# A change to a kernel

A Trainium2 kernel in Tile. Each change is traced through the code before it is run; then its result is given, and at the end why.

## The inputs

From the reference program:

~~~python
D_MODEL = 1024
BATCH = 1
SEQ = 256
DEPTH = 1
ATT_HEADS = 8
ATT_HEAD_DIM = 128
ATT_WIDTH = ATT_HEADS * ATT_HEAD_DIM
MOBA_BLOCK = 256
MOBA_TOPK = 3
Q_CHUNK = 128
ROPE_THETA = 500000.0
ROPE_DIM = ATT_HEAD_DIM // 4
GDN_HEADS = 8
GDN_KDIM = 128
GDN_VDIM = 128
GDN_KWIDTH = GDN_HEADS * GDN_KDIM
GDN_VWIDTH = GDN_HEADS * GDN_VDIM
CONV_WIDTH = 4
GDN_CHUNK = 64
EPS = 1e-6
NEG = -1e30
IN_SPLITS = [ATT_WIDTH, ATT_WIDTH, ATT_WIDTH, ATT_WIDTH,
             GDN_KWIDTH, GDN_KWIDTH, GDN_VWIDTH, GDN_VWIDTH,
             GDN_HEADS, GDN_HEADS,
             D_MODEL, D_MODEL]
IN_COLS = int(sum(IN_SPLITS))
IN_OFFSETS = [int(o) for o in np.cumsum(IN_SPLITS)[:-1]]
PLE_DIM = 256
MLA_HEADS = 8
MLA_NOPE_DIM = 64
MLA_ROPE_DIM = 32
MLA_V_DIM = 64
Q_LORA_RANK = 384
KV_LORA_RANK = 256
SB_HEADS = 8
SB_HEAD_DIM = 64
MLA_WIDTH = MLA_HEADS * MLA_V_DIM
SB_WIDTH = SB_HEADS * SB_HEAD_DIM
MIX_WIDTH = MLA_WIDTH + SB_WIDTH
ROPE_THETA_2 = 10000.0
Q_BLOCK = 128
def setup_inputs(seed=0):
    out = dict(first_inputs(seed))
    for name, value in second_inputs(seed + 1).items():
        if name != "x":
            out[name + "_2"] = value
    return out
def setup_inputs(seed=0):
    import zlib
    import numpy as np
    out = dict(_drawn_inputs(seed))
    spreads = {}
    factors = {'b_router_2': 2.797, 'b_gu_2': 8.0, 'b_dn_2': 8.0, 'g_ple_2': 22.497}
    for name, (base, spread) in spreads.items():
        noise = np.random.default_rng([zlib.crc32(name.encode()), seed]).standard_normal(out[name].shape)
        drawn = base * np.exp(spread * noise) if base else spread * noise
        out[name] = __import__('jax').numpy.asarray(drawn.astype(out[name].dtype))
    for name, factor in factors.items():
        out[name] = (out[name] * factor).astype(out[name].dtype)
    return out
~~~

## The kernel

This version passes the check below. Parts that the changes do not touch are left out, as marked.

~~~python
from contextlib import ExitStack
import concourse.bass as bass
import concourse.tile as tile
from concourse import mybir
from concourse._compat import with_exitstack
F32 = mybir.dt.float32
F32R = mybir.dt.float32r
I32 = mybir.dt.int32
U32 = mybir.dt.uint32
AF = mybir.ActivationFunctionType
ALU = mybir.AluOpType
AX = mybir.AxisListType
P = 128
S = 256
D = 1024
NEG = -1e30
# ... lines 17 to 46 left out
    off, at = {}, 0
# ... lines 48 to 54 left out
def tile_net(ctx: ExitStack, tc: tile.TileContext, a: dict, dbg=None):
    nc = tc.nc
    V, A, G, T, SY = nc.vector, nc.scalar, nc.gpsimd, nc.tensor, nc.sync
    dbg = dbg or {}
    cst = ctx.enter_context(tc.tile_pool(name="cst", bufs=1))
    st = ctx.enter_context(tc.tile_pool(name="st", bufs=1))
    sm = ctx.enter_context(tc.tile_pool(name="sm", bufs=4))
# ... lines 62 to 71 left out
    ident = cc("ident")
    RAW, HL = 3, 2
    raws = [(st, RAW)]
    parts = [(st, HL)]
# ... lines 76 to 83 left out
        raw = pool.tile([P, 2048], F32, name="raw", bufs=nb)
        SY.dma_start(raw[:, :kc * n].rearrange("p (k n) -> p k n", k=kc), src.rearrange("(k p) n -> p k n", p=P))
        return raw
    def piece(src, kc, n, raw=None):
# ... lines 88 to 101 left out
    def proj_rows(pp, w, W, xh, xl, evac, raw=(), wide=2, name="pm"):
# ... lines 103 to 125 left out
    def proj_tok_g(pp, w, xh, xl, nk, n, evac, raw=None):
        ps = [pp.tile([P, 512], F32, name="pm") for _ in range(2)]
        step = min(nk, 2048 // n)
        for k0 in range(0, nk, step):
            kc = min(step, nk - k0)
            hi, lo = piece(w[k0 * P:(k0 + kc) * P], kc, n, raw and raw[k0 // step])
            for t in range(2):
                ts = slice(t * P, (t + 1) * P)
                for k in range(kc):
# ... lines 135 to 137 left out
                    T.matmul(ps[t][:, :n], xl[:, k0 + k, ts], hi[:, k], start=False, stop=last)
# ... lines 139 to 142 left out
    def proj_tok_first(pp, w, xh, xl, n, evac, between, raw=(None, None)):
        step = 2048 // n
        pcs = [piece(w[k0 * P:min(k0 + step, 8) * P], min(step, 8 - k0), n, raw[k0 // step]) for k0 in (0, step)]
        for t in range(2):
            ts = slice(t * P, (t + 1) * P)
            ps = pp.tile([P, 512], F32, name="pm")
            for k in range(8):
                hi, lo = (x_[:, k % step] for x_ in pcs[k // step])
                T.matmul(ps[:, :n], xh[:, k, ts], hi, start=k == 0, stop=False)
                T.matmul(ps[:, :n], xh[:, k, ts], lo, start=False, stop=False)
                T.matmul(ps[:, :n], xl[:, k, ts], hi, start=False, stop=k == 7)
# ... lines 154 to 156 left out
    def proj_T_g(pp, w, xh, xl, nk, evac, raw=None):
        ps = [pp.tile([P, 512], F32, name="pm") for _ in range(2)]
        for k0 in range(0, nk, 4):
            hi, lo = piece(w[k0 * P:(k0 + 4) * P], 4, 512, raw and raw[k0 // 4])
            for b in range(2):
                for j in range(2):
                    ns = slice((2 * b + j) * P, (2 * b + j + 1) * P)
                    o = ps[b][:, j * 256:(j + 1) * 256]
                    for k in range(4):
                        first = k0 + k == 0 and j == 0
                        last = k0 + k == nk - 1 and j == 1
                        T.matmul(o, hi[:, k, ns], xh[:, k0 + k], start=first, stop=False)
                        T.matmul(o, hi[:, k, ns], xl[:, k0 + k], start=False, stop=False)
                        T.matmul(o, lo[:, k, ns], xh[:, k0 + k], start=False, stop=last)
                    yield 1.3
        for b in range(2):
            evac(b, ps[b].rearrange("p (j t) -> p j t", j=2))
        yield 0.0
# ... lines 175 to 179 left out
    def proj_T(*x):
        drain(proj_T_g(*x))
    def together(fill, gens, per=2.5):
        gens = list(gens)
        while True:
            alive = []
            for g in gens:
                for r in g:
                    alive.append(g)
# ... lines 189 to 191 left out
            while fill is not None and (t < per or not gens):
# ... lines 193 to 197 left out
                else:
                    gens.append(r)
            if fill is None and not gens:
                return
    class Pool:
        def __init__(self, pool, **bufs):
            self.pool, self.bufs = pool, bufs
        def tile(self, shape, dt, name):
            return self.pool.tile(shape, dt, name=name, bufs=self.bufs[name])
    class Pair:
        def __init__(self, w):
            self.t = [w.tile([P, 4, S], F32R, name="w4") for _ in range(2)]
        def __getitem__(self, key):
            _, c, sl = key if len(key) == 3 else (*key, slice(None))
            return self.t[c // 4][:, c % 4, sl]
        def part(self, c0, n, sl=slice(None)):
# ... lines 214 to 220 left out
    def rsqrt(ss, n, scale, eps, name):
        t = sm.tile([P, 16], F32, name="rs_t")
        r = sm.tile([P, 16], F32, name=name)
        V.tensor_scalar(t[:, :n], ss, scale, eps, ALU.mult, ALU.add)
        G.tensor_tensor(r[:, :n], t[:, :n], cc("nhalf")[:, :n], ALU.pow)
        return r
    def transpose(out, in_):
        k = in_.shape[0]
        T.transpose(out, in_, ident[:k, :k])
    def bc(ap, n):
        return ap[:, :, None].broadcast_to([ap.shape[0], ap.shape[1], n])
    def bm(ap, n):
        return ap[:, None, :].broadcast_to([ap.shape[0], n, ap.shape[1]])
    def split(hi, lo, src):
        A.copy(hi, src)
# ... lines 236 to 245 left out
    def norm_T(wk, pm, x, gname, xh, xl, tiles=(0, 1)):
        for t in tiles:
# ... lines 248 to 252 left out
            for b in range(2):
                ps = pm.tile([P, 4, P], F32, name="pm")
                for j in range(4):
                    transpose(ps[:, j], u[:, (4 * b + j) * P:(4 * b + j + 1) * P])
                uT = wk.tile([P, 4, P], F32, name="w2")
                V.tensor_tensor(uT, ps, bc(vecs(gname, 4 * b, 4), P), ALU.mult)
                ts = slice(t * P, (t + 1) * P)
                split(xh.part(4 * b, 4, ts), xl.part(4 * b, 4, ts), uT)
    def softmax_T(wk, pm, heads, qT, kT, scale, normalise, res):
# ... lines 262 to 264 left out
        for t in range(2):
# ... lines 266 to 270 left out
            for b in range(t + 1):
                ps = pm.tile([P, per, kn], F32, name="pm")
# ... lines 273 to 275 left out
                V.tensor_tensor(pr[:, b * per:(b + 1) * per, :kn], ps, bm(cc("cneg")[:, 256 - kn:], per), ALU.add)
            yield 0.0
            V.tensor_reduce(mx, pr[:, :, :kn], AX.X, ALU.max)
            V.tensor_scalar(mx, mx, -scale, None, ALU.mult)
            for j in range(4):
                A.activation(pr[:, j, :kn], pr[:, j, :kn], AF.Exp, bias=mx[:, j:j + 1], scale=scale,
# ... lines 282 to 287 left out
        dst = [wk.tile([P, 4, P], F32, name="w2") for _ in range(3)]
        for i, (pr, k0) in enumerate(((p0, 0), (p1, 0), (p1, P))):
            ps = pm.tile([P, 4, P], F32, name="pm")
            for j in range(4):
                transpose(ps[:, j], pr[:, j, k0:k0 + P])
            A.copy(dst[i], ps)
            PT.append(dst[i])
            yield 0.0
        res.append((PT, rsum))
    def rope(wk, dst, src, cos2, sin2, nh):
        t1 = wk.pool.tile([P, 8, 32], F32, name="rp1", bufs=2)[:, :nh]
        t2 = wk.pool.tile([P, 8, 32], F32, name="rp2", bufs=2)[:, :nh]
        V.tensor_tensor(t1, src, bm(cos2, nh), ALU.mult)
        V.tensor_tensor(t2[:, :, 0:16], src[:, :, 16:32], bm(sin2[:, 0:16], nh), ALU.mult)
        V.tensor_tensor(t2[:, :, 16:32], src[:, :, 0:16], bm(sin2[:, 16:32], nh), ALU.mult)
        V.tensor_tensor(dst, t1, t2, ALU.add)
    keep = Pool(ctx.enter_context(tc.tile_pool(name="keep", bufs=1)), w4=4)
    cp = ctx.enter_context(ExitStack())
    pp = cp.enter_context(tc.tile_pool(name="pp", bufs=4, space=bass.MemoryType.PSUM))
    with ExitStack() as c1:
        wk = c1.enter_context(tc.tile_pool(name="wk", bufs=1))
        pm = c1.enter_context(tc.tile_pool(name="ps", bufs=4, space=bass.MemoryType.PSUM))
        NB = {"w4": 18, "w2": 16, "w1": 4}
# ... lines 311 to 313 left out
        ps = pm.tile([P, P], F32, name="pm")
        transpose(ps[:, :8], v0)
        V.tensor_copy(vT[:, :8], ps[:, :8])
        xh = Pair(w)
        xl = Pair(w)
        norm_T(w, pm, x, "pre_norm_w", xh, xl)
        ctab.append(wk.tile([P, cuts[3] - cuts[2]], F32, name="C2"))
        for i in (2, 1):
            SY.dma_start(ctab[i], a["const"][:, cuts[i]:cuts[i + 1]])
        uinc, ustr, lstr, ones = (cc(k) for k in ("uinc", "ustr", "lstr", "ones"))
# ... lines 324 to 327 left out
        at = 0
# ... lines 329 to 334 left out
        ps = pm.tile([P, P], F32, name="pm")
# ... lines 336 to 343 left out
        def angles():
# ... lines 345 to 350 left out
            V.tensor_tensor(ang, bc(posf, 16), bm(cc("inv2"), 2), ALU.mult)
# ... lines 352 to 358 left out
            V.tensor_scalar(kk, kk, MAGIC, None, ALU.subtract)
# ... lines 360 to 380 left out
        def decays():
            hi, lo = piece(w_in[:, 8192:8208], 8, 16)
            ps = pp.tile([16, 256], F32, name="pm")
            for k in range(8):
                T.matmul(ps, hi[:, k], xh[:, k], start=k == 0, stop=False)
                T.matmul(ps, hi[:, k], xl[:, k], start=False, stop=False)
                T.matmul(ps, lo[:, k], xh[:, k], start=False, stop=k == 7)
                yield 0.4
            bt = w.tile([P, 256], F32, name="w1")
            A.copy(bt[:16], ps)
            yield 1.0
            ps = pm.tile([P, 2, 16], F32, name="pm")
            for t in range(2):
                transpose(ps[:, t], bt[:16, t * P:(t + 1) * P])
            A.activation(bet, ps[:, :, 0:8], AF.Tanh, scale=0.5)
            V.tensor_tensor(gg, ps[:, :, 8:16], bm(dtb, 2), ALU.add)
# ... lines 397 to 400 left out
            sp = sm.tile([P, 2, 8], F32, name="sp")
            A.activation(sp, gg, AF.Abs)
            A.activation(sp, sp, AF.Exp, scale=-1.0)
            A.activation(sp, sp, AF.Ln, bias=1.0)
            V.scalar_tensor_tensor(gg, gg, 0.0, sp, ALU.max, ALU.add)
            V.scalar_tensor_tensor(gg, gg, -1.0, bm(ea, 2), ALU.mult, ALU.mult)
            yield 1.0
            ps = pm.tile([P, 4, 8], F32, name="pm")
# ... lines 409 to 414 left out
            V.tensor_tensor(kdf, ps[:, 2], Gc, ALU.subtract)
# ... lines 416 to 418 left out
        def conv_half(hh, res):
            for i in range(3):
                cv = w.tile([P, 4, S], F32, name="w4")
                def ev(b, ps, i=i, cv=cv):
                    xpad = wk.tile([P, 2, 260], F32, name="xpad", bufs=2)
                    V.memset(xpad[:, :, 0:3], 0.0)
                    A.copy(xpad[:, :, 3:259], ps)
# ... lines 426 to 433 left out
                    th = w.tile([P, 2, S], F32, name="w2")
                    A.activation(th, o, AF.Tanh, scale=0.5)
                    V.scalar_tensor_tensor(o, th, 1.0, o, ALU.add, ALU.mult)
                base = 4096 + i * 1024 + hh * 512
                yield from proj_T_g(pp, w_in[:, base:base + 512], xh, xl, 8, ev, first if hh == i == 0 else None)
                res.append(cv)
                if hh == i == 0:
                    yield from decays()
# ... lines 442 to 444 left out
            ps = pm.tile([P, 4, P], F32, name="pm")
# ... lines 446 to 450 left out
        def gdn_half(hh, cq, ck, cv):
            hs = slice(hh * 4, hh * 4 + 4)
            KQ = [w.tile([P, 4, 2, P], F32, name="w4") for _ in range(2)]
            KT = w.tile([P, 4, S], F32, name="w4")
            vb = w.tile([P, 2, 4, P], F32, name="w4")
            kdec = w.tile([P, 4, P], F32, name="w2")
            MT, QK, TT, Ts = [], [], [], []
            for t in range(2):
                ts = slice(t * P, (t + 1) * P)
                dm = w.tile([P, 4, P], F32, name="w2")
                gl = w.tile([P, 4, P], F32, name="w2")
                for j in range(4):
                    A.activation(gl[:, j], lstr, AF.Copy, scale=gg[:, t, hh * 4 + j:hh * 4 + j + 1])
                ps = heads4(lambda j: gl[:, j], lambda j: uinc)
                A.activation(dm, ps, AF.Exp)
                V.tensor_tensor(dm, dm, bm(uinc, 4), ALU.mult)
                yield 0.0
                tk = {}
                for nm, src, sc in (("q", cq, P ** -0.5), ("k", ck, None)):
                    dst = tk[nm] = w.tile([P, 4, P], F32, name="w2")
                    ps = four(lambda j, o: transpose(o, src[:, j, ts]))
                    sq = w.tile([P, 4, P], F32, name="w2")
# ... lines 473 to 480 left out
                kb = w.tile([P, 4, P], F32, name="w2")
                V.tensor_tensor(kb, tk["k"], bc(bet[:, t, hs], P), ALU.mult)
                if t == 0:
                    V.tensor_tensor(kdec, tk["k"], bc(kdf[:, hs], P), ALU.mult)
                ps = four(lambda j, o: transpose(o, cv[:, j, ts]))
                V.tensor_tensor(vb[:, t], ps, bc(hbet[:, t, hs], P), ALU.mult)
                yield 0.0
                for src, dst in ((tk["k"], KT[:, :, ts]), (kb, KQ[t][:, :, 0]), (tk["q"], KQ[t][:, :, 1])):
                    ps = four(lambda j, o: transpose(o, src[:, j]))
                    A.copy(dst, ps)
# ... lines 491 to 493 left out
                    ps = pm.tile([P, 2, 2, P], F32, name="pm")
# ... lines 495 to 498 left out
                MT.append(mq[:, :, 0])
                QK.append(mq[:, :, 1])
                tt = w.tile([P, 4, P], F32, name="w2")
                V.tensor_tensor(tt, MT[t], bm(cc("nm1t"), 4), ALU.mult)
                V.tensor_tensor(tt, tt, bm(ident, 4), ALU.add)
                yield 0.0
                ps = four(lambda j, o: transpose(o, tt[:, j]))
                tn = w.tile([P, 4, P], F32, name="w2")
                A.copy(tn, ps)
                TT.append(tt)
                Ts.append(tn)
                yield 0.0
            for li, s in enumerate(LEVELS):
                ev = [Ts[t].rearrange("p h (b o s) -> p h b o s", o=2, s=s)[:, :, :, 0] for t in range(2)]
                ys, pss = [], []
                for t in range(2):
                    ps = pm.tile([P, 4, 64], F32, name="pm")
                    for j in range(4):
                        T.matmul(ps[:, j], MT[t][:, j], ev[t][:, j], start=True, stop=True)
                    y = w.tile([P, 4, 64], F32, name="w1")
                    V.tensor_tensor(y, ps, bm(cc("levels")[:, li * 64:(li + 1) * 64], 4), ALU.mult)
                    ys.append(y)
                yield 0.0
                if s == 64:
                    for t in range(2):
                        ps = pm.tile([P, 4, 64], F32, name="pm")
                        for j in range(4):
                            T.matmul(ps[:64, j], ys[t][:, j], TT[t][:, j, 64:], start=True, stop=True)
                        V.tensor_tensor(TT[t][:64, :, 64:], TT[t][:64, :, 64:], ps[:64], ALU.subtract)
                    break
                for t in range(2):
                    ps = pm.tile([P, 4, 64], F32, name="pm")
                    for j in range(4):
                        T.matmul(ps[:, j], TT[t][:, j], ys[t][:, j], start=True, stop=True)
                    V.tensor_tensor(ev[t], ev[t], ps.rearrange("p h (b s) -> p h b s", s=s), ALU.subtract)
                yield 0.0
                for t in range(2):
                    ps = four(lambda j, o: transpose(o, Ts[t][:, j]))
                    tt = w.tile([P, 4, P], F32, name="w2")
                    A.copy(tt, ps)
                    TT[t] = tt
                yield 0.0
            vn = [w.tile([P, 4, P], F32, name="w2") for _ in range(2)]
            st_ = w.tile([P, 4, P], F32, name="w2")
            ps = heads4(lambda j: TT[0][:, j], lambda j: vb[:, 0, j])
            A.copy(vn[0], ps)
            yield 0.0
            ps = heads4(lambda j: kdec[:, j], lambda j: vn[0][:, j])
            A.copy(st_, ps)
# ... lines 548 to 550 left out
            A.copy(o[:, 0], ps)
            ps = heads4(lambda j: KQ[1][:, j, 0], lambda j: st_[:, j])
            R = w.tile([P, 4, P], F32, name="w2")
# ... lines 554 to 558 left out
            A.copy(vn[1], ps)
            ps = heads4(lambda j: KQ[1][:, j, 1], lambda j: st_[:, j])
            V.tensor_tensor(o[:, 1], ps, bc(expG[:, 1, hs], P), ALU.mult)
# ... lines 562 to 565 left out
            oT = w.tile([P, 4, S], F32, name="w4")
            oTb[hh] = oT
            for t in range(2):
                sq = w.tile([P, 4, P], F32, name="w2")
# ... lines 570 to 576 left out
                A.activation(oT[:, :, t * P:(t + 1) * P], ps, AF.Copy, scale=gdnw)
            yield 0.0
        oTa = [None, None]
        def attn_proj(hh, tok):
            for i, nm in enumerate("qkv"):
                z = w.tile([P, 2, 4, P], F32, name="w4")
                def ev(t, ps, z=z, nm=nm):
                    p3 = ps.rearrange("p (h d) -> p h d", h=4)
                    A.copy(z[:, t], p3)
# ... lines 586 to 589 left out
                yield from proj_tok_g(pp, w_in[:, base:base + 512], xh, xl, 8, 512, ev)
                tok[nm] = z
        def attn_half(hh, tok):
            qk = {}
            for nm in "qk":
                d = w.tile([P, 4, S], F32, name="w4")
                for t in range(2):
                    ps = four(lambda j, o: transpose(o, tok[nm][:, t, j]))
                    A.copy(d[:, :, t * P:(t + 1) * P], ps)
# ... lines 599 to 601 left out
            yield from softmax_T(w, pm, range(4), lambda h: qk["q"][:, h], lambda h: qk["k"][:, h], P ** -0.5, True, res)
            PT, _ = res[0]
            oT = w.tile([P, 4, S], F32, name="w4")
# ... lines 605 to 607 left out
            A.activation(oT[:, :, 0:P], ps, AF.Copy, scale=0.5)
            yield 0.0
            ps = pm.tile([P, 4, P], F32, name="pm")
# ... lines 611 to 613 left out
            A.activation(oT[:, :, P:], ps, AF.Copy, scale=0.5)
            yield 0.0
        def z_half(base, hh, res):
            sz = w.tile([P, 4, S], F32, name="w4")
            def ev(b, ps):
                th = w.tile([P, 2, S], F32, name="w2")
                A.activation(th, ps, AF.Tanh, scale=0.5)
                V.scalar_tensor_tensor(sz[:, 2 * b:2 * b + 2], th, 1.0, ps, ALU.add, ALU.mult)
            yield from proj_T_g(pp, w_in[:, base + hh * 512:base + hh * 512 + 512], xh, xl, 8, ev)
            res.append(sz)
        def gate_half(br, hh, res):
            gt = w.tile([P, 4, S], F32, name="w4")
            def ev(b, ps):
                A.activation(gt[:, 2 * b:2 * b + 2], ps, AF.Tanh, scale=0.5)
            base = 8208 + br * 1024 + hh * 512
            yield from proj_T_g(pp, w_in[:, base:base + 512], xh, xl, 8, ev)
            res.append(gt)
        sza, szb, gates = [], [], []
        def fill():
            c0, c1_, t0, t1 = [], [], {}, {}
            yield from conv_half(0, c0)
            yield gdn_half(0, *c0)
            yield from attn_proj(0, t0)
            yield from conv_half(1, c1_)
            yield gdn_half(1, *c1_)
            yield attn_half(0, t0)
            yield from attn_proj(1, t1)
            yield attn_half(1, t1)
            for hh in range(2):
                yield from z_half(3072, hh, sza)
            for hh in range(2):
                yield from gate_half(0, hh, gates)
            for hh in range(2):
                yield from z_half(7168, hh, szb)
            for hh in range(2):
                yield from gate_half(1, hh, gates)
# ... lines 650 to 653 left out
        mg = [w.tile([P, 4, S], F32, name="w4") for _ in range(2)]
        for br, (sz, wn) in enumerate(((sza, "w_branch_a"), (szb, "w_branch_b"))):
# ... lines 656 to 659 left out
            for hh in range(2):
# ... lines 661 to 668 left out
                proj_T(pp, a[wn][0][:, hh * 512:hh * 512 + 512], oh, ol, 8, ev)
        mh = Pair(w)
        ml = Pair(w)
        for hh in range(2):
            h_ = mh.part(hh * 4, 4)
            A.activation(h_, mg[hh], AF.Copy, scale=0.5)
            V.scalar_tensor_tensor(ml.part(hh * 4, 4), mg[hh], 0.5, h_.bitcast(F32), ALU.mult, ALU.subtract)
# ... lines 676 to 679 left out
        def ev(t, nh, ps):
            o = oo[t][:, nh * 512:nh * 512 + 512]
            A.copy(o, ps)
            j = w.tile([P, 512], F32, name="w2")
# ... lines 684 to 691 left out
            if t == 0:
                norm_T(w, pm, hres, "g_attn_2", xh, xl, (0,))
        xh = Pair(keep)
        xl = Pair(keep)
        proj_rows(pp, w, a["w_out"][0], mh, ml, ev)
# ... lines 697 to 699 left out
        w_in2 = a["w_in_2"][0]
# ... lines 701 to 710 left out
        def latent(src, n, c0_, gname):
            for t in range(2):
                ts = slice(t * P, (t + 1) * P)
# ... lines 714 to 716 left out
                sq = w.tile([P, 512], F32, name="w2")
# ... lines 718 to 723 left out
                ps = pm.tile([P, 4, P], F32, name="pm")
                for j in range(m):
                    transpose(ps[:, j], sq[:, j * P:(j + 1) * P])
                uT = w.tile([P, 4, P], F32, name="w2")
                V.tensor_tensor(uT[:, :m], ps[:, :m], bc(vecs(gname, 0, m), P), ALU.mult)
                split(lh.part(c0_, m, ts), ll.part(c0_, m, ts), uT[:, :m])
                yield 0.0
        def lora(g):
            def ev(t, ps):
                p3 = ps.rearrange("p (h d) -> p h d", h=4)
                q3 = qtok[t][:, 4 * g:4 * g + 4]
                A.copy(q3[:, :, 0:64], p3[:, :, 0:64])
                rope(w, q3[:, :, 64:96], p3[:, :, 64:96], c2f[:, t], s2f[:, t], 4)
            yield from proj_tok_g(pp, a["w_uq_2"][0][:, g * 384:(g + 1) * 384], lh, ll, 3, 384, ev)
            def ev2(t, ps):
                p3 = ps.rearrange("p (h d) -> p h d", h=4)
                A.copy(ktok[t][:, 4 * g:4 * g + 4, 0:64], p3[:, :, 0:64])
                A.copy(vm[:, t, 4 * g:4 * g + 4], p3[:, :, 64:128])
            yield from proj_tok_g(pp, a["w_ukv_2"][0][:, g * 512:(g + 1) * 512], View(lh, 4), View(ll, 4), 2, 512, ev2)
        def mla(g):
            qT = w.tile([P, 4, S], F32, name="w4")
            kT = w.tile([P, 4, S], F32, name="w4")
            for src, dst in ((qtok, qT), (ktok, kT)):
                for t in range(2):
                    ps = pm.tile([P, 4, P], F32, name="pm")
                    for j in range(4):
                        transpose(ps[:96, j], src[t][:, 4 * g + j])
                    A.copy(dst[:96, :, t * P:(t + 1) * P], ps[:96])
                yield 0.0
            res = []
            yield from softmax_T(w, pm, range(4), lambda h: qT[:96, h], lambda h: kT[:96, h], 96 ** -0.5, False, res)
            PT, rsum = res[0]
            for t in range(2):
                ps = pm.tile([P, 4, 64], F32, name="pm")
                for j in range(4):
                    for kt in range(t + 1):
                        T.matmul(ps[:, j], PT[t + kt][:, j], vm[:, kt, 4 * g + j], start=kt == 0, stop=kt == t)
                V.tensor_tensor(om[:, t, 4 * g:4 * g + 4], ps, bc(rsum[:, t], 64), ALU.mult)
# ... lines 762 to 796 stand in the diff
                for j in range(2):
                    T.matmul(ps[:, j], lstr, sp0[:, 2 * b + j], start=True, stop=False)
                    T.matmul(ps[:, j, P:], ones, sp1[:, 2 * b + j], start=False, stop=True)
                V.tensor_tensor(ls0[:, 2 * b:2 * b + 2], ls0[:, 2 * b:2 * b + 2], ps, ALU.subtract)
                yield 0.0
            ps = pm.tile([P, 4, P], F32, name="pm")
            T.matmul(ps, lstr, sp1, start=True, stop=True)
# ... lines 804 to 811 stand in the diff
                for j in range(4):
                    hs = slice((4 * g + j) * 64, (4 * g + j) * 64 + 64)
                    i = 2 * (j % 2) + j // 2
                    T.matmul(ps[:, j], ls0[:, i, t * P:(t + 1) * P], vs[:, 0, hs], start=True, stop=t == 0)
                    if t:
# ... lines 817 to 823 stand in the diff
            sq = w.tile([P, 512], F32, name="w2")
            ss = sm.tile([P, 1], F32, name="n_ss")
            A.activation(sq, sf, AF.Square, accum_out=ss)
            r = rsqrt(ss, 1, 1.0 / 512, EPS, "n_r")
            V.tensor_scalar(sq, sf, r[:, :1], None, ALU.mult)
            ps = pm.tile([P, 4, P], F32, name="pm")
            for j in range(4):
                transpose(ps[:, j], sq[:, j * P:(j + 1) * P])
            uT = w.tile([P, 4, P], F32, name="w2")
            V.tensor_tensor(uT, ps, bc(vecs(gname, 0, 4), P), ALU.mult)
            mh, ml = turned
            split(mh.part(c0_, 4, ts), ml.part(c0_, 4, ts), uT)
        def out_part(t, nh, hi, lo, c0_):
            ts = slice(t * P, (t + 1) * P)
            mh, ml = turned
            ps = acc[2 * t + nh]
            for k in range(4):
                T.matmul(ps, mh[:, c0_ + k, ts], hi[:, k], start=c0_ + k == 0, stop=False)
                T.matmul(ps, mh[:, c0_ + k, ts], lo[:, k], start=False, stop=False)
                T.matmul(ps, ml[:, c0_ + k, ts], hi[:, k], start=False, stop=c0_ + k == 7)
        def out_first():
            while len(ready) < 2:
                yield 0.0
            turned.extend(Pair(keep) for _ in range(2))
# ... lines 848 to 853 stand in the diff
                for t in range(2):
                    out_part(t, nh, hi, lo, 0)
                    yield 0.0
        def fill2():
            proj_tok_first(pp, w_in2[:, 0:384], xh, xl, 384, lambda t, ps: A.copy(cq[:, t], ps),
                           lambda: norm_T(w, pm, hres, "g_attn_2", xh, xl, (1,)))
# ... lines 860 to 869 stand in the diff
            yield from lora(1)
            yield mla(1)
            yield from proj_tok_g(pp, w_in2[:, 1696:2208], xh, xl, 8, 512, lambda t, ps: A.copy(vs[:, t], ps))
            wo.extend(rows_piece(a["w_o_2"][0], i) for i in (0, 2, 1, 3))
            yield out_first()
            yield stick(0, qsT, ksT, vs)
            yield stick(1, qsT, ksT, vs)
        together(fill2(), [])
        for t in range(2):
            out_T(osb, t, 4, "g_out_sb_2")
        count[0] = RAW
    RAW2 = 4
    LEAD = 2
    raw2 = ctx.enter_context(tc.tile_pool(name="raw2", bufs=1))
    raws.append((raw2, RAW2))
    parts.append((raw2, 2))
    NE = 32
    NJ = 15
    wgu = a["w_gu_2"].rearrange("o e d f -> (o e d) f")
    wdn = a["w_dn_2"].rearrange("o e d f -> (o e d) f")
    def pieces(places):
        for i in range(len(places) + 1):
            if i < len(places):
                r = places[i]["row"]()
                for k in range(8):
                    yield wgu[bass.ds(r + k * P, P)], 1, 2 * D
            if i:
                r = places[i - 1]["row"]()
                for q in range(4):
                    yield wdn[bass.ds(r + q * 2 * P, 2 * P)], 2, D
    def ahead(order, n, pool=None):
        return [(load(src, kc, m, pool), kc, m) for src, kc, m in (next(order) for _ in range(n))]
    def in_register(ap):
        r = []
        def row():
            if not r:
                r.append(nc.values_load(ap, engines=[mybir.EngineType.SP], min_val=0, max_val=NE - 1) * D)
            return r[0]
        return row
    with ExitStack() as c3:
        kp = c3.enter_context(tc.tile_pool(name="kp", bufs=1))
# ... lines 911 to 937 left out
        with ExitStack() as c4:
# ... lines 939 to 948 left out
            ones, ustr = sums[:, 0], sums[:, 1]
# ... lines 950 to 954 left out
            ready = ahead(order, RAW + RAW2)
# ... lines 956 to 959 left out
            def turn(t, b):
                hs = slice(b * 512, b * 512 + 512)
                V.tensor_tensor(us[t][:, hs], hres[:, t, hs], gmo[:, hs], ALU.mult)
                ps = pm.tile([P, 4, P], F32, name="pm")
                for j in range(4):
                    transpose(ps[:, j], us[t][:, (4 * b + j) * P:(4 * b + j + 1) * P])
                A.copy(uTs[t][:, 4 * b:4 * b + 4], ps)
                sq = wk.tile([P, 512], F32, name="sq")
                A.activation(sq, hres[:, t, hs], AF.Square, accum_out=ssq[:, t, b:b + 1])
                if b:
                    s1 = sm.tile([P, 1], F32, name="po_s1")
                    V.tensor_tensor(s1, ssq[:, t, 0:1], ssq[:, t, 1:2], ALU.add)
                    rr.append(rsqrt(s1, 1, 1.0 / D, EPS, "n_r"))
            def choose(t):
                lg = lgs[t]
                ps = pm.tile([P, NE], F32, name="pm")
# ... lines 976 to 986 left out
            for g in range(4):
                ps = pm.tile([P, P], F32, name="pm")
                transpose(ps, brs[g])
                A.copy(bguT[:, g * 8:(g + 1) * 8].rearrange("p e c -> p (e c)"), ps)
            count[1] = HL
            rest = [piece(None, 4, 512, w_) for w_ in wo[2:]]
            for t in range(2):
                for nh in range(2):
                    out_part(t, nh, *rest[nh], 4)
                    o = hres[:, t, nh * 512:nh * 512 + 512]
                    V.tensor_tensor(o, o, acc[2 * t + nh], ALU.add)
# ... lines 998 to 1003 left out
            ps = pm.tile([P, 3, NE], F32, name="pm")
            T.matmul(ps[:, 0], ustr, sel[:, 0], start=True, stop=True)
            T.matmul(ps[:, 1], ones, sel[:, 0], start=True, stop=False)
            T.matmul(ps[:, 1], ustr, sel[:, 1], start=False, stop=True)
# ... lines 1008 to 1012 left out
            for t in range(2):
                uh.append(keep.tile([P, D], F32R, name="w4"))
                ul.append(keep.tile([P, D], F32R, name="w4"))
                A.activation(uh[t], us[t], AF.Copy, scale=rr[t][:, :1])
                V.scalar_tensor_tensor(ul[t], us[t], rr[t][:, :1], uh[t].bitcast(F32), ALU.mult, ALU.subtract)
# ... lines 1018 to 1029 left out
        def changes():
            w1 = lambda nm: kp.tile([P, NE], F32, name=nm)
            most, mi, mf = kp.tile([P, 8], F32, name="most"), kp.tile([P, 8], U32, name="mi"), kp.tile([P, 1], F32, name="mf")
            x, n0 = w1("x"), w1("n0")
# ... lines 1034 to 1046 left out
            for src, dst, own in ((vm_, vp, vo), (gate, gp, None)):
                x2 = kp.tile([P, 2, NE], F32, name="x2")
                V.tensor_tensor(x2, src, bm(o0, 2), ALU.mult)
                e = kp.tile([P, 2], F32, name="e", bufs=2)
                V.tensor_reduce(e, x2, AX.X, ALU.add)
                V.tensor_tensor(dst, src, bm(n0, 2), ALU.mult)
# ... lines 1053 to 1062 left out
            V.tensor_tensor(x3, bc(o0, 16), bm(bguT[:, DBL], NE), ALU.mult)
# ... lines 1064 to 1067 left out
        def overflow():
# ... lines 1069 to 1072 left out
            V.tensor_tensor(ov, ov, st0, ALU.subtract)
# ... lines 1074 to 1082 left out
            V.tensor_tensor(st0, ce, ov, ALU.subtract)
# ... lines 1084 to 1087 left out
        pm = c3.enter_context(tc.tile_pool(name="pm4", bufs=4, space=bass.MemoryType.PSUM))
        def gather(bs):
# ... lines 1090 to 1098 left out
            for b in range(4):
                ps = pm.tile([P, 2, 2, 2, 64], F32, name="pm")
                for c_ in range(2):
                    ds_ = slice((2 * b + c_) * P, (2 * b + c_ + 1) * P)
# ... lines 1103 to 1105 left out
                if len(bs) < nb:
                    A.copy(xs[:, 2 * b:2 * b + 2], ps)
                else:
                    for i in range(nb):
                        A.copy(xs[:, 2 * b:2 * b + 2, i], ps[:, :, :, i])
                yield
        def scatter_rows(b):
            dg = wk.tile([P, 2, 2, 64], F32, name="dg", bufs=1)
            for t in range(2):
                for i, v in enumerate(b["v"]):
                    n = 3 - len(b["v"])
                    V.tensor_scalar(dg[:, t, i:i + n], bm(iota, n), v(t), b["g"](t), ALU.is_equal, ALU.mult)
            yield
            ps = pm.tile([P, 2, P], F32, name="pm")
# ... lines 1120 to 1122 left out
            A.copy(dgT, ps)
            b["dg"] = dgT
            yield
        def activation(b):
            n = len(b["v"])
            m = 8 // n
            for z in range(n):
                gl = []
                for i in range(2):
                    ps = pm.tile([P, m, 64 * n], F32, name="pm")
                    for c_ in range(m):
                        h = b["hs"][i][:, (z * m + c_) * P:(z * m + c_ + 1) * P]
                        if n == 1:
                            T.matmul(ps[:, c_], h, cc("fold"), start=True, stop=True)
                        else:
                            transpose(ps[:, c_], h)
                    g = wk.tile([P, m, 64 * n], F32, name="sw", bufs=3)
                    V.tensor_tensor(g, ps, bc(b["bias"]()[:, i * 8 + z * m:i * 8 + z * m + m], 64 * n), ALU.add)
                    if i:
                        V.tensor_scalar(g, g, 7.0, -7.0, ALU.min, ALU.max)
                    else:
                        V.tensor_scalar(g, g, 7.0, None, ALU.min)
                        A.activation(g, g, AF.Silu, scale=1.702)
                    gl.append(g)
                    yield
                g, l = gl
                V.scalar_tensor_tensor(g, l, 1.0, g, ALU.add, ALU.mult)
                act = wk.tile([P, m, 2, 64 * n], F32R, name="act", bufs=2)
                A.activation(act[:, :, 0], g, AF.Copy, scale=1 / 1.702)
                V.scalar_tensor_tensor(act[:, :, 1], g, 1 / 1.702, act[:, :, 0].bitcast(F32), ALU.mult, ALU.subtract)
                b["act"].append(act)
                yield
        def combine(bs):
            ys, dgs = [b["y"] for b in bs], [b["dg"] for b in bs]
            for t in range(2):
                for nh in range(2):
                    ns = slice(nh * 512, nh * 512 + 512)
                    ps = pm.tile([P, 512], F32, name="pm")
# ... lines 1161 to 1168 left out
            ps = pm.tile([P, 16], F32, name="pm")
# ... lines 1170 to 1173 left out
        def run(places, order, ready, more=None):
            pairs = []
            for p in places:
                if pairs and sum(len(b["v"]) for b in pairs[-1] + [p]) <= 2:
                    pairs[-1].append(p)
                else:
                    pairs.append([p])
# ... lines 1181 to 1183 left out
            def nxt():
                while len(staged) <= LEAD and left[0]:
                    left[0] -= 1
                    if not ready:
                        ready.extend(ahead(order, 1))
                    raw, kc, m = ready.pop(0)
                    staged.append(piece(None, kc, m, raw))
                return staged.pop(0)
            def parts_of(x):
                if x.shape[-1] == 64:
# ... lines 1194 to 1200 left out
            def chore():
                while chores:
# ... lines 1203 to 1207 left out
            def flush():
                while chores:
# ... lines 1210 to 1213 left out
            chores.append(scatter_rows(places[0]))
            done = []
            for i in range(n + 1):
                if i < n:
# ... lines 1218 to 1221 left out
                    for k in range(8):
# ... lines 1223 to 1226 left out
                        for q in range(4):
                            product(hp[q], x, ws, 0, slice(q * 512, q * 512 + 512), k == 0, k == 7)
# ... lines 1229 to 1231 left out
                    b["hs"] = [wk.tile([P, D], F32, name="hs", bufs=2) for _ in range(2)]
                    for j in range(4):
                        A.copy(b["hs"][j // 2][:, j % 2 * 512:j % 2 * 512 + 512], hp[j])
                    chores.append(activation(b))
                if i:
                    b = places[i - 1]
                    if i == n:
                        while len(b["act"]) < len(b["v"]):
                            chore()
                    yp = [pm.tile([P, 512], F32, name="pm") for _ in range(2)]
                    for q in range(4):
                        ws = nxt()
                        for k in range(2):
# ... lines 1245 to 1247 left out
                            for n_ in range(2):
                                product(yp[n_], aw, ws, k, slice(n_ * 512, n_ * 512 + 512), q + k == 0, q == 3 and k == 1)
# ... lines 1250 to 1252 left out
                    for n_ in range(2):
                        A.copy(b["y"][:, n_ * 512:n_ * 512 + 512], yp[n_])
                    done.append(b)
                if i + 1 < n:
                    chores.append(scatter_rows(places[i + 1]))
                if len(done) == 2 or done and i >= n - 1:
                    chores.append(combine(done))
                    done = []
                for p in pairs[1:]:
                    j = places.index(p[0])
                    if i == max(0, j - (3 if j < DBL else 2)):
                        chores.append(gather(p))
                if more and i in more:
                    chores.append(more[i]())
            flush()
        def biases():
# ... lines 1269 to 1271 left out
            ps = pm.tile([P, 2, P], F32, name="pm")
# ... lines 1273 to 1275 left out
            for t in range(2):
                for nh in range(2):
                    ns = slice(nh * 512, nh * 512 + 512)
                    ps = pm.tile([P, 512], F32, name="pm")
# ... lines 1280 to 1282 left out
        def further():
            both = raws[:], parts[:]
            raws[:], parts[:] = raws[:1], parts[1:]
            count[:] = [0, 0]
            nov = nc.values_load(novi[0:1, 0:1], min_val=0, max_val=NJ)
            with tc.If(nov > 0):
                with tc.For_i(0, nov) as jv:
# ... lines 1290 to 1298 left out
                    V.tensor_scalar(x1, st0, jf, -64.0, ALU.subtract, ALU.mult)
# ... lines 1300 to 1311 left out
                    V.tensor_scalar(cur[:, 0], cur[:, 0], bs[:, 0:1], None, ALU.subtract)
# ... lines 1313 to 1317 left out
            raws[:], parts[:] = both
# ... lines 1319 to 1321 left out
        def embed():
# ... lines 1323 to 1325 left out
            ps = pm.tile([P, 2, 2, P], F32, name="pm")
# ... lines 1327 to 1329 left out
            pT = wk.tile([P, 2, S], F32, name="sw", bufs=3)
# ... lines 1331 to 1333 left out
            pv.append(wk.tile([P, 2, D], F32, name="xs", bufs=2))
            for t in range(2):
                for nh in range(2):
                    ps = pm.tile([P, 512], F32, name="pm")
                    for k in range(2):
                        T.matmul(ps, pT[:, k, t * P:(t + 1) * P], w_[:, k, nh * 512:nh * 512 + 512], start=k == 0, stop=k == 1)
                    A.copy(pv[0][:, t, nh * 512:nh * 512 + 512], ps)
                    yield
        run(places, order, ready, {-1: [gates(), changes(), overflow()], 2: biases, NE - 2: embed})
# ... lines 1343 to 1351 left out
        xh = Pair(keep)
        xl = Pair(keep)
# ... lines 1354 to 1359 left out
        for t in range(2):
            ts = slice(t * P, (t + 1) * P)
            for b in range(2):
                ps = pm.tile([P, 4, P], F32, name="pm")
# ... lines 1364 to 1367 left out
                split(xh.part(4 * b, 4, ts), xl.part(4 * b, 4, ts), uT)
# ... lines 1369 to 1371 left out
            rr.append(total(t))
        ssq = sm.tile([P, 2, 2], F32, name="po_ss")
        def ev(t, nh, ps):
            ns = slice(nh * 512, nh * 512 + 512)
            o = hres[:, t, ns]
            sg = wk.tile([P, 512], F32, name="sw", bufs=3)
            A.activation(sg, ps, AF.Sigmoid, scale=rr[t][:, :1])
# ... lines 1379 to 1388 left out
        class Rest:
            names = ["hs", "hs", "y", "y"]
            def tile(self, shape, dt, name):
                return wk.tile(shape, dt, name=self.names.pop(), bufs=2)
        proj_rows(ph, Rest(), a["w_ple_gate_2"][0], xh, xl, ev, gate_w, 3, "ph")
# ... lines 1394 to 1397 left out
def kernel(**inputs):
    import numpy as np
    import concourse.bacc as bacc
    from concourse.bass_utils import run_bass_kernel_spmd
    nc = bacc.Bacc("TRN2", target_bir_lowering=False, num_devices=1)
    arrays, aps = {}, {}
    for name in _INS + ["const"]:
        v = np.ascontiguousarray(_CARR if name == "const" else inputs[name])
        arrays[f"in_{name}_dram"] = v
        aps[name] = nc.dram_tensor(f"in_{name}_dram", v.shape, mybir.dt.from_np(v.dtype), kind="ExternalInput").ap()
    aps["out"] = nc.dram_tensor("out_0_dram", (1, S, D), F32, kind="ExternalOutput").ap()
# ... lines 1409 to 1412 left out
~~~

## The check

Each version is built for the chip and then run in the instruction-level simulator with its race detector on. The run must end, and the outputs must be finite and agree with the reference within bounds. A version can fail by a data race, a semaphore race, a deadlock, NaN or inf, wrong values, a read of memory that it has not written, or a refusal by the build. The simulator fills memory that was never written with NaN and refuses most reads of bytes that still belong to an earlier tile. Tile gives a tile its slot at its first write; tiles of one tag take their slots in the order in which the code first writes them, while other ready work may be reordered; a deadlock over slots is found when the kernel is built.

## Change 1, to the kernel above

~~~diff
--- before.py
+++ after.py
@@ -762,35 +762,35 @@
                 yield 0.0
             ready.append(g)
         SC = 64 ** -0.5
+        uneg = w.tile([P, P], F32, name="w1")
         def stick(g, qsT, ksT, vs):
             sp0 = w.tile([P, 4, S], F32, name="w4")
             sp1 = w.tile([P, 4, P], F32, name="w2")
             ls0 = w.tile([P, 4, S], F32, name="w4")
             ls1 = w.tile([P, 4, P], F32, name="w2")
-            parts = []
+            zs = []
             for par in range(2):
                 rs = slice(64 * par, 64 * par + 64)
-                z0 = pm.tile([P, 2, S], F32, name="pm")
-                z1 = pm.tile([P, 2, P], F32, name="pm")
+                hs = slice(2 * par, 2 * par + 2)
+                z0 = pp.tile([P, 512], F32, name="pm").rearrange("p (i q) -> p i q", i=2)
+                z1 = pp.tile([P, 512], F32, name="pm")[:, :2 * P].rearrange("p (i q) -> p i q", i=2)
                 for i in range(2):
-                    T.matmul(z0[:, i], ksT[rs, 2 * g + i, 0:P], qsT[rs, 2 * g + i], start=True, stop=True)
-                    T.matmul(z1[:, i], ksT[rs, 2 * g + i, P:], qsT[rs, 2 * g + i, P:], start=True, stop=True)
-                hs = slice(2 * par, 2 * par + 2)
+                    T.matmul(z0[:, i], ksT[rs, 2 * g + i, 0:P], qsT[rs, 2 * g + i], start=True, stop=False)
+                    T.matmul(z1[:, i], ksT[rs, 2 * g + i, P:], qsT[rs, 2 * g + i, P:], start=True, stop=False)
+                for i in range(2):
+                    T.matmul(z0[:, i, 0:P], ident, uneg, start=False, stop=True)
+                    T.matmul(z1[:, i], ident, uneg, start=False, stop=True)
                 for z, sp, ls in ((z0, sp0[:, hs], ls0[:, hs]), (z1, sp1[:, hs], ls1[:, hs])):
-                    A.activation(ls, z, AF.Abs, scale=SC)
+                    A.activation(ls, z, AF.Abs)
                     A.activation(ls, ls, AF.Exp, scale=-1.0)
-                    V.tensor_scalar(sp, z, SC, 0.0, ALU.mult, ALU.max)
-                    zz = w.tile([P, 2, S], F32, name="w2")[:, :, :z.shape[2]]
-                    V.tensor_scalar(zz, z, SC, 0.0, ALU.mult, ALU.min)
-                    parts.append((sp, ls, zz))
+                    zs.append((z, sp, ls))
                 yield 0.0
             for ls in (ls0, ls1):
                 A.activation(ls, ls, AF.Ln, bias=1.0)
-            for sp, ls, zz in parts:
-                V.tensor_tensor(sp, sp, ls, ALU.add)
-                V.tensor_tensor(ls, zz, ls, ALU.subtract)
-            V.tensor_tensor(sp0[:, :, 0:P], sp0[:, :, 0:P], bm(ustr, 4), ALU.mult)
-            V.tensor_tensor(sp1, sp1, bm(ustr, 4), ALU.mult)
+            for z, sp, ls in zs:
+                V.scalar_tensor_tensor(sp, z, 0.0, ls, ALU.max, ALU.add)
+                V.scalar_tensor_tensor(ls, z, 0.0, ls, ALU.min, ALU.subtract)
+            free.append(g)
             yield 0.0
             for b in range(2):
                 ps = pm.tile([P, 2, S], F32, name="pm")
@@ -804,8 +804,6 @@
             V.tensor_tensor(ls1, ls1, ps, ALU.subtract)
             A.activation(ls0, ls0, AF.Exp)
             A.activation(ls1, ls1, AF.Exp)
-            V.tensor_tensor(ls0[:, :, 0:P], ls0[:, :, 0:P], bm(ustr, 4), ALU.mult)
-            V.tensor_tensor(ls1, ls1, bm(ustr, 4), ALU.mult)
             yield 0.0
             for t in range(2):
                 ps = pm.tile([P, 4, 64], F32, name="pm")
@@ -817,7 +815,7 @@
                         T.matmul(ps[:, j], ls1[:, i], vs[:, 1, hs], start=False, stop=True)
                 A.copy(osb[:, t, 4 * g:4 * g + 4], ps)
                 yield 0.0
-        wo, acc, turned, ready = [], [], [], []
+        wo, acc, turned, ready, free = [], [], [], [], []
         def out_T(src, t, c0_, gname):
             ts = slice(t * P, (t + 1) * P)
             sf = src[:, t].rearrange("p h d -> p (h d)")
@@ -848,6 +846,8 @@
             for t in range(2):
                 out_T(om, t, 0, "g_out_mla_2")
                 yield 0.0
+            while len(free) < 2:
+                yield 0.0
             acc.extend(pp.tile([P, 512], F32, name="pm") for _ in range(4))
             for nh in range(2):
                 hi, lo = piece(None, 4, 512, wo[nh])
@@ -860,10 +860,11 @@
             yield latent(cq, 384, 0, "g_cq_2")
             yield from proj_tok_g(pp, w_in2[:, 384:672], xh, xl, 8, 288, lambda t, ps: A.copy(ckv[:, t], ps))
             yield latent(ckv, 256, 4, "g_ckv_2")
+            V.tensor_scalar(uneg, ustr, -1.0, -NEG, ALU.add, ALU.mult)
             qsT = w.tile([P, 4, S], F32, name="w4")
             ksT = w.tile([P, 4, S], F32, name="w4")
             vs = w.tile([P, 2, 512], F32, name="w4")
-            yield from proj_T_g(pp, w_in2[:, 672:1184], xh, xl, 8, lambda b, ps: A.copy(qsT[:, 2 * b:2 * b + 2], ps))
+            yield from proj_T_g(pp, w_in2[:, 672:1184], xh, xl, 8, lambda b, ps: A.activation(qsT[:, 2 * b:2 * b + 2], ps, AF.Copy, scale=SC))
             yield from lora(0)
             yield mla(0)
             yield from proj_T_g(pp, w_in2[:, 1184:1696], xh, xl, 8, lambda b, ps: A.copy(ksT[:, 2 * b:2 * b + 2], ps))
~~~

### Trace

**Step 1. Hunks in order.**
- `uneg` is a new SBUF tile, tag `w1`, [128,128] F32.
- `stick`: z0 and z1 move from PSUM tag `pm` of pool `pm` to tag `pm` of pool `pp`. The matmuls by `ident` and `uneg` are added. The scale SC, `zz`, the eager clamps and the two `ustr` multiplies go. z is now read after Ln, and `free.append(g)` is new.
- The multiplies of ls0 and ls1 by `ustr` after the last Exp go.
- `free` is a new Python list.
- `out_first` waits for `len(free) == 2` before it makes `acc` (four `pp` tiles).
- `fill2` writes `uneg` and evacuates qsT with scale SC.

**Step 2. Value of `uneg`.** `V.tensor_scalar(uneg, ustr, -1.0, -NEG, ALU.add, ALU.mult)` gives (1-1)·1e30 = 0 where `ustr` is 1 and (0-1)·1e30 = -1e30 elsewhere. It is written in `fill2` before either stick is yielded, so the read in `T.matmul(z0[:, i, 0:P], ident, uneg, ...)` has its writer. With `ident` stationary, the product is `uneg` itself: 0·(-1e30) is a zero, not NaN.

**Step 3. Do masked entries make NaN?** Take z = -1e30. Abs gives 1e30, Exp with scale -1 gives 0, and Ln(0+1) gives 0. Then sp = max(z,0)+0 = 0 and ls = min(z,0)-0 = -1e30. Subtracting `ps` leaves a huge negative number and the last Exp gives 0. Thus the removed `ustr` multiplies are replaced in principle, and no NaN arises here.

**Step 4. The scale.** SC = 1/8 is now applied by `A.activation(qsT[...], ps, AF.Copy, scale=SC)`. Every score carries it once, since Abs and the clamps no longer do. A power of two changes no rounding. SC is assigned before `fill2` runs.

**Step 5. Operand rules.** `V.scalar_tensor_tensor(sp, z, 0.0, ls, ALU.max, ALU.add)` has one tensor in PSUM (z) and one in SBUF (ls). The Trainium skill's PSUM page allows at most one PSUM tensor input for VectorE, so this is legal. z0 is 2·256·4 = 2048 bytes, one bank. z1 uses the first 1024 bytes of its bank.

**Step 6. Written-bits in z0.** For one par the PE order is:
1. `z0[:, 0]`, start=True: clears the bank's bits, sets columns 0-255.
2. `z0[:, 1]`, start=True, same bank: clears all of the bank's bits again, sets columns 256-511.
3. `z0[:, 0, 0:P]` with `uneg`, start=False.

Does the third one add? The Trainium skill's PSUM page says that a matmul with first_mm clears the bits of the whole 2 KiB bank on the quadrants written, and that a later one without it overwrites where the bit is clear. Columns 0-127 are clear after the second matmul, so the third overwrites the scores with 0 or -1e30. For i = 1 the bits are set and the addition happens. z1 goes the same way: columns 0-127 (i = 0) are overwritten, columns 128-255 add. So two of the four heads in each stick lose their diagonal-block scores. On a chip that is a wrong value with no error raised. `proj_T_g` avoids this with `first = k0 + k == 0 and j == 0`.

**Step 7. Slots of `pp`.** The pool has `bufs=4`, and z0, z1 and `acc` share its tag `pm`. One stick makes four z tiles. When is a z tile released? Its last readers are the two `V.scalar_tensor_tensor` lines, which follow `A.activation(ls, ls, AF.Ln, bias=1.0)` over all of ls0 and ls1. That Ln reads the halves for par 0 and for par 1, and the par 1 halves come from the par 1 z tiles. So no z tile of a stick can be released before all four of that stick have been written and their Abs and Exp have run.

**Step 8. How do the two sticks interleave?** `fill2` ends with `yield out_first()`, `yield stick(0, ...)`, `yield stick(1, ...)`. In `together` the loop is `while fill is not None and (t < per or not gens):` with `else: gens.append(r)`. The lines between are left out. The printed branch only appends a generator, so nothing visible raises t between the three yields, and all three join in one pass. The pass `for g in gens: for r in g: alive.append(g)` advances each generator. The line that leaves the inner loop is left out, but a generator appended once per pass implies one step each.

Run by hand, with slots A-D free once the last projection has been evacuated:
- Pass 1: `out_first` yields at `ready` or at `free`. stick 0, par 0: z0 → A, z1 → B. stick 1, par 0: z0 → C, z1 → D.
- Pass 2: stick 0, par 1: z0 needs a slot, and all four are held. stick 1, par 1 stands behind it.
- Pass 3: stick 0's Ln and clamps would release A and B.

**Step 9. Can anything break the wait?** stick 0's par 1 z0 is first written only when a slot is freed. A and B are freed by stick 0's clamps, which need Ln of ls0, which needs Exp of par 1, which needs that same z0. C and D are freed by stick 1's clamps, which need stick 1's par 1 tiles; these come later in the tag and need slots too. Could the scheduler write stick 0's par 1 ahead of stick 1's par 0? No: tiles of one tag are first written in code order. The cycle stands. The old code read z only by Abs and the two clamps inside the par loop, so each slot came free without Ln.

**Step 10. `out_first` and `free`.** The `free` gate keeps `acc` from taking `pp` slots before both sticks have issued their z reads. `free.append(g)` runs at trace time in pass 3, so the Python loop itself ends. It does not touch the contest between the two sticks, which is where the four slots run out.

**Step 11. Remaining places.** `uneg` holds one of the four `w1` slots; w1 users on left-out lines after its write cannot be judged. Removing `zz` only lessens `w2` pressure. The `ident` matmuls take 128 rows after 64-row ones into the same bank; the page on TensorE states that matmuls complete in program order.

**Step 12. Weighing.** Two faults are found: the cleared written-bits (wrong values on a chip) and the slot cycle in `pp` (found when the kernel is built). The second is met first and depends on the code's own write order. Its one soft spot is the left-out lines of `together`; were the sticks not in lockstep, the fault of step 6 would be met instead. The forecast is a deadlock over the `pp` slots.

Verdict before the run: it deadlocks (chance of passing: 3 in 100).

### Result

The version deadlocked.

~~~text
DeadlockException: Deadlock detected!
Tile pm_5173 (needed by I-5175, InstMatmult from kernel.py::778) is waiting for a slot of tag 'pm' (without tag= or offset=, a tile's tag is its name) of pool 'pp' (bufs=4); all of that tag's slots are held by pm_5134, pm_5135, pm_5152, pm_5153.
Tile raw_5515 (needed by I-5516, InstDMACopy from kernel.py::85) is waiting for a slot of tag 'raw' (without tag= or offset=, a tile's tag is its name) of pool 'st' (bufs=3); all of that tag's slots are held by raw_5116, raw_5118, raw_5513.
If the tiles on a line above must be live at the same time, raise bufs= for their tag or give some of them another tag.
  line 1410, in kernel: with tile.TileContext(nc) as tc:
~~~

## Trying a fix

Steps 7 to 9 found it: pm_5173 is the par 1 `z0` (I-5175, line 778), held off by both sticks' par 0 pairs, pm_5134/pm_5135 and pm_5152/pm_5153; raw_5515 likely stalls behind them. One stick's scoring must finish first. Step 6's cleared bits need mending too.

~~~diff
--- before.py
+++ after.py
@@ -778,5 +778,4 @@
                     T.matmul(z0[:, i], ksT[rs, 2 * g + i, 0:P], qsT[rs, 2 * g + i], start=True, stop=False)
                     T.matmul(z1[:, i], ksT[rs, 2 * g + i, P:], qsT[rs, 2 * g + i, P:], start=True, stop=False)
-                for i in range(2):
                     T.matmul(z0[:, i, 0:P], ident, uneg, start=False, stop=True)
                     T.matmul(z1[:, i], ident, uneg, start=False, stop=True)
@@ -785,5 +784,4 @@
                     A.activation(ls, ls, AF.Exp, scale=-1.0)
                     zs.append((z, sp, ls))
-                yield 0.0
             for ls in (ls0, ls1):
                 A.activation(ls, ls, AF.Ln, bias=1.0)
~~~

Without the yield, stick 0 traces four z tiles, Ln and clamps before stick 1's first z tile, so four slots suffice, and `acc` follows both. Each mask now adds before the next start=True clears its bank's bits, and finished data stays. Left-out users of `w1` and the mix of 64-row and 128-row matmuls in one bank remain risks, but small ones against two faults closed from printed code. Chance of passing: 85 in 100.

The patched version passed the check.

The run confirms that the patched version builds and agrees with the reference; it was not run on a chip. The patch cures the fault for the check: a stick's last reads of z are traced before the next stick's z tiles. It gives up the alternation of the two sticks between the `par` rounds. The new operations stay, but the moved masks change what a chip would compute: each `uneg` matmul now adds to the scores, where by step 6 those for `i` = 0 would have overwritten them on a chip. The moved masks were not tested apart from the removed `yield 0.0`, so neither hunk is proven alone.

## Why change 1 failed

Tiles of one tag are first written in code order, as "The check" states, so a slot wait cannot be cured by a release that depends on the waiting tile itself or on a later tile of that tag. Before the change z lay in tiles made by `pm.tile`, not `pp.tile`, and was read only inside the `par` loop, so no slot of z waited for the Ln; the `zz` tiles, of tag `w2`, did.

On a chip. The build stops while the instructions are being ordered, so no program exists and nothing reaches a chip.

The trace in hindsight. The forecast was right, by the right cause; steps 7 to 9 decided it. Three details of steps 7 to 9 are wrong, and none changes the verdict. Step 7 says that a release needs all four tiles of a stick, but the Ln of `ls0` needs only the two `z0` tiles and the Ln of `ls1` only the two `z1` tiles; the cycle stands, since the second `z0` is the tile that waits. Step 9 frees B by the Ln of `ls0`, but B holds a `z1` tile and waits for the Ln of `ls1`, and so for the par 1 `z1`, which comes after the waiting `z0` in the tag. Step 8 lets `out_first` yield at `free` in pass 1, but the printed `yield 0.0` after each `out_T` comes before that gate. Step 8 rested on left-out lines of `together` for the lockstep; the holders in the message, two pairs, agree with it. Step 6, the second `start=True` clearing the bank's bits so that the `uneg` matmul overwrites columns 0-127, was never reached by the failing run (not run). It follows from the skill's PSUM page, and the patched version no longer has it: each `uneg` matmul now comes before the next `start=True` in its bank.

To carry over. When tiles that were read at once become held until a later step that needs the next tiles of the same tag, count the slots over all generators advanced in turn, not over one alone.
